# A change to a kernel

A Trainium2 kernel in raw Bass. Each change is traced through the code before it is run; then its result is given, and at the end why.

## The inputs

From the reference program:

~~~python
D_MODEL = 1024
BATCH = 1
SEQ = 1024
DEPTH = 1
DEC_BATCH = 8
DEC_SEQ = 8
PAST_LEN = 1024
PAGE_SIZE = 128
SB_HEADS = 8
SB_HEAD_DIM = 64
SB_WIDTH = SB_HEADS * SB_HEAD_DIM
Q_BLOCK = 128
SB_BIAS_INIT = -6.0
SSM_INNER = D_MODEL
SSM_HEAD_DIM = 64
SSM_HEADS = SSM_INNER // SSM_HEAD_DIM
SSM_GROUPS = 2
SSM_STATE = 128
CONV_WIDTH = 4
SSM_CHUNK = 128
CONV_DIM = SSM_INNER + 2 * SSM_GROUPS * SSM_STATE
PEER_HEADS = 8
PEER_KEYS = 128
PEER_EXPERTS = PEER_KEYS * PEER_KEYS
PEER_KEY_DIM = 256
PEER_TOPK = 16
PEER_TOKEN_BLOCK = 128
EPS = 1e-6
IN_SPLIT_SIZES = (SB_WIDTH, SB_WIDTH, SB_WIDTH, SSM_INNER, CONV_DIM, SSM_HEADS, D_MODEL, D_MODEL)
IN_PROJ_COLS = 3 * SB_WIDTH + SSM_INNER + CONV_DIM + SSM_HEADS + 2 * D_MODEL
kernel_name = 'hybrid_stickbreak_ssd_peer_decode_step'
~~~

The reference program's inputs, by name, type and shape:

~~~text
x_prompt: float32 [1, 1024, 1024]
x_sample: float32 [8, 8, 1024]
cache_k: float32 [1, 80, 128, 8, 64]
cache_v: float32 [1, 80, 128, 8, 64]
state_conv: float32 [1, 8, 3, 1536]
state_ssm: float32 [1, 8, 16, 64, 128]
page_table: int32 [8, 8]
c_prompt: float32 [1, 1024]
c_sample: float32 [8, 1024]
norm1_w: float32 [1, 1024]
norm2_w: float32 [1, 1024]
w_ada: float32 [1, 1024, 6144]
b_ada: float32 [1, 6144]
w_in: float32 [1, 1024, 6160]
sb_bias: float32 [1, 8]
conv_w: float32 [1, 4, 1536]
conv_b: float32 [1, 1536]
dt_bias: float32 [1, 16]
a_log: float32 [1, 16]
d_skip: float32 [1, 16]
ssm_norm_w: float32 [1, 1024]
w_br_attn: float32 [1, 512, 1024]
w_br_ssm: float32 [1, 1024, 1024]
w_out: float32 [1, 1024, 1024]
peer_w_query: float32 [1, 1024, 2048]
peer_keys1: float32 [1, 128, 128]
peer_keys2: float32 [1, 128, 128]
peer_u: float32 [1, 16384, 1024]
peer_v: float32 [1, 16384, 1024]
norm_f_w: float32 [1024]
~~~

## The kernel

This version passes the check below. Parts that the changes do not touch are left out, as marked.

~~~python
from contextlib import ExitStack, contextmanager
import numpy as np
import concourse.bass as bass
from concourse import mybir
ALU = mybir.AluOpType
ACT = mybir.ActivationFunctionType
AX = mybir.AxisListType
F32 = mybir.dt.float32
F16 = mybir.dt.float16
I32 = mybir.dt.int32
U32 = mybir.dt.uint32
P = 128
D = 1024
KC = D // P
SEQ = 1024
NSEQ = 8
LS = 8
TS = NSEQ * LS
T = SEQ + TS
# ... lines 20 to 23 left out
SH, SP_ = 16, 64
NG, NST = 2, 128
# ... lines 26 to 32 left out
TILES = SEQ // P
# ... lines 34 to 50 left out
CH_Q, CH_K, CH_Z, CH_X, CH_G = 0, 4, 8, 16, 28
NCH = 44
RING = 4
MOD_FIRST = 2 * KC
NMOD = 6 * KC
C_ONE, C_NEG, C_NTRI, C_TRI, C_STRICT, C_ID, C_IOTA, C_BTRI, C_BSTRICT, C_SEQ, C_PAIR, C_TOK, C_SIDE = (
    0, 128, 256, 384, 512, 640, 768, 896, 960, 1024, 1032, 1096, 1098)
NCONST = 1100
W_N1, W_N2, W_NF, W_SSM, W_DSKIP, W_BADA, W_SB, W_CB, W_CW, W_DTB, W_AL = (
    0, 8, 16, 24, 32, 40, 88, 96, 108, 156, 172)
NPAR = 188
class Chain:
    def __init__(self, eng, sem, passed=None):
        self.eng, self.sem, self.passed, self.base, self.n = eng, sem, passed, 0, 0
    def mark(self, ins):
        self.n += 1
        ins.then_inc(self.sem, 1)
        return self.base + self.n
    def wait(self, count):
        self.eng.wait_ge(self.sem, count)
    def link(self, ins):
        self.wait(self.mark(ins))
# ... lines 73 to 76 left out
    def turns(self, i, count, per):
        start = self.base + self.n
        self.base, self.n = i * per + start, 0
        yield
        assert self.n == per, (self.n, per)
        self.base, self.n = start + count * per, 0
# ... lines 83 to 103 left out
def build(nc, a):
    with ExitStack() as top:
        taken = []
        def sem(name):
            taken.append(nc.alloc_semaphore(name=name))
            return taken[-1]
        def keep(name, shape, dt=F32):
            return top.enter_context(nc.sbuf_tensor(name, shape, dt))
        s = dict(
            const=keep("const", [P, NCONST]),
            par=keep("par", [P, NPAR]),
            mod=keep("mod", [P, 48, 1 + NSEQ]),
            h_top=keep("h_top", [P, 1]),
            cond_act=keep("cond_act", [P, KC, 1 + NSEQ]),
            h=keep("h", [P, KC, T]),
            rstd=keep("rstd", [P, T]),
            gain=keep("gain", [P, KC, 1 + NSEQ]),
# ... lines 121 to 129 stand in the diff
                nc.clear_and_free_semaphores(taken)
                taken.clear()
                nc.all_engine_barrier()
# ... lines 133 to 139 stand in the diff
        a["g"] = nc.dram_tensor("tmp_g", (NK, P, TD), F32, kind="Internal").ap()
        a["g_rows"] = nc.dram_tensor("tmp_g_rows", (NK, P, ROW_W), F32, kind="Internal").ap()
        s["row_v"], s["row_g"] = keep("row_v", [P, NROWS], U32), keep("row_g", [P, NROWS], U32)
        s["row_gate"] = keep("row_gate", [P, NROWS])
        with nc.sbuf_tensor("h_parts", [P, 2, KC, T], F16) as s["h16"], \
                nc.sbuf_tensor("u_chunks", [P, 4, KC, P], F32) as s["u"], \
                nc.sbuf_tensor("u_parts", [P, 2, 4, KC, P], F16) as s["u16"]:
# ... lines 147 to 153 left out
class Norm:
    def __init__(self, nc, sem, name, src, squares, s, psum, chunks=KC, rstd=None):
        self.nc, self.src, self.sq, self.s, self.psum, self.chunks = nc, src, squares, s, psum, chunks
# ... lines 157 to 162 left out
    def squares(self, act, loaded=None):
# ... lines 164 to 194 left out
def modulated(dve, link, s, src, dst, norm_w, shift, scale, scaled):
# ... lines 196 to 205 left out
    own = dst[:, :, SEQ:T].rearrange("p k (s l) -> p k s l", l=LS)
# ... lines 207 to 215 left out
    def __init__(self, nc, ctx, sem, name, a, s, first, count, ring, spare, step=STEP, also=()):
        self.a, self.s, self.first, self.count, self.ring = a, s, first, count, ring
        self.step, self.also = step, also
        fresh = ring - len(spare)
        own = ctx.enter_context(nc.sbuf_tensor(name + "_sweep", [P, fresh, KC * P], F32)) if fresh else None
# ... lines 221 to 239 left out
        self.s, self.ps = s, psum
# ... lines 241 to 246 left out
        self.found, self.turned, self.powered, self.spread, self.ready = (
            sem("tops_found"), sem("tops_turned"), sem("powered"), sem("scales_spread"), sem("scales_ready"))
# ... lines 249 to 252 left out
    def spread_out(self, pe, c):
        pe.wait_ge(self.powered, c + 1)
        pe.matmul(self.ps[:, P:P + 2 * self.N], self.s["const"][0:self.ROWS, C_ONE:C_ONE + P],
                  self.diag[:, :, :], start=True, stop=True).then_inc(self.spread, 1)
# ... lines 257 to 264 left out
        ident = self.s["const"][0:self.ROWS, C_ID:C_ID + self.N].unsqueeze(1)
# ... lines 266 to 274 left out
        mm = pe.matmul(bank, left(x), right(y), start=first and x == 0 and y == 0, stop=last and x == 1)
# ... lines 276 to 292 left out
        ring = ctx.enter_context(nc.sbuf_tensor("ada_ring", [P, MOD_FIRST, KC, P], F32))
        cond = ctx.enter_context(nc.sbuf_tensor("cond", [P, KC, N], F32))
        rows = ctx.enter_context(nc.sbuf_tensor("mod_rows", [N, MOD_FIRST, P], F32))
        cond_act = s["cond_act"]
        mod_ps = ctx.enter_context(nc.psum_tensor("mod_ps", [N, GROUPS, 512], F32))
# ... lines 298 to 301 left out
        ada_in = [sem(f"ada_in{g}") for g in range(GROUPS)]
        cond_ready = sem("cond_ready")
        mod_summed, rows_ready, mod_turned = sem("mod_summed"), sem("mod_rows_ready"), sem("mod_turned")
# ... lines 305 to 365 left out
        def sb(name, shape):
            return ctx.enter_context(nc.sbuf_tensor(name, shape, F32))
        ring = sb("in_ring", [P, RING, KC, P])
# ... lines 369 to 379 left out
        state = sb("state", [P, 12, NSEQ, CW - 1])
        tail = sb("tail", [P, 12, 1 + NSEQ, CW - 1])
        ps = ctx.enter_context(nc.psum_tensor("in_ps", [P, 2 * NS, 512], F32))
# ... lines 383 to 403 left out
        sweep = Sweep(nc, ctx, sem, "proj", a, s, 0, SWEPT, 2, [s["rstd"][:, 0:KC * P]])
# ... lines 405 to 644 left out
                    dve.tensor_tensor(s["dt_tok"][0:n, t, :], ps_dt[0:n, 0:SH],
                                      s["par"][0:n, W_DTB:W_DTB + SH], ALU.add).then_inc(dt_taken, 1)
# ... lines 647 to 649 left out
def attend_phase(nc, a, s, sem):
    with ExitStack() as ctx:
        def sb(name, shape):
            return ctx.enter_context(nc.sbuf_tensor(name, shape, F32))
# ... lines 654 to 677 left out
        z_rows = sb("z_rows", [P, NPAGE * PAGE])
# ... lines 679 to 711 left out
        const = s["const"]
# ... lines 713 to 730 left out
        with nc.Block() as block:
# ... lines 732 to 741 left out
                def load(h, u):
                    row = h * HD if isinstance(h, int) else bass.ds(h * HD, HD)
                    rows = slice(row, row + HD) if isinstance(h, int) else row
                    sp.dma_start(q[:, u, :], q_rows[rows, 0:SEQ]).then_inc(qk_in[u], 16)
                    sp.dma_start(k[:, u, :], k_rows[rows, 0:SEQ]).then_inc(qk_in[u], 16)
# ... lines 747 to 1015 left out
                    dve.tensor_copy(bias, s["par"][:, bass.ds(i * 2 + (u + W_SB), 1)] if not isinstance(i, int) else
                                    s["par"][:, i * 2 + u + W_SB:i * 2 + u + W_SB + 1]).then_inc(bias_in_v, 1)
# ... lines 1018 to 1072 left out
            def _(act):
# ... lines 1074 to 1100 left out
                def take_past(i):
# ... lines 1102 to 1104 left out
                    for g in range(2):
                        rows = slice(g * HD, (g + 1) * HD)
                        to = o_s[rows, at, :].rearrange("p o (x e l) -> p (o x) e l", e=2, l=LS)
                        ins = act.copy(to, src[rows, :, :, g * LS:(g + 1) * LS])
                    ins.then_inc(s_o_taken, 1)
                def sample(i, u, n):
                    first = isinstance(i, int) and u == 0
# ... lines 1112 to 1129 left out
                def head(i, u):
# ... lines 1131 to 1149 left out
                    def take(half, after):
                        act.wait_ge(pv_done, base + after)
                        rows = slice(half * HD, (half + 1) * HD)
                        act.copy(out[rows, u, :], os_[rows, :]).then_inc(o_taken, 1)
# ... lines 1154 to 1165 left out
                    for half in range(2):
                        cols = slice(half * HALF, (half + 1) * HALF)
                        act.dma_start(a["o"][bass.ds(at, HD) if not isinstance(i, int) else slice(at, at + HD), cols],
                                      out[half * HD:(half + 1) * HD, u, :]).then_inc(o_out[u], 16)
# ... lines 1170 to 1172 left out
def ssd_phase(nc, a, s, sem):
    with ExitStack() as ctx:
        def sb(name, shape):
            return ctx.enter_context(nc.sbuf_tensor(name, shape, F32))
        def ps(name, cols):
# ... lines 1178 to 1208 stand in the diff
        h0_in, st_out = [sem(f"h0_in{u}") for u in range(2)], [sem(f"st_out{u}") for u in range(2)]
        last_out = sem("last_out")
        own_b, s_free = sem("own_b"), sem("s_free")
        const, par = s["const"], s["par"]
        ident = const[:, C_ID:C_ID + P]
        h0 = sb("h0", [P, 2, D])
        bseq = sb("bseq", [P, 2, NG, NST])
# ... lines 1216 to 1222 stand in the diff
        mod_turned = sem("mod_rest_turned")
        h1 = sb("h1", [P, 2, D])
        def heads(t, g):
            return t[:, g * PER_G:(g + 1) * PER_G, :]
# ... lines 1227 to 1250 stand in the diff
                    if q >= 2:
# ... lines 1252 to 1259 left out
                    sp.wait_ge(st_out[u], 16 * (NSEQ // 2))
# ... lines 1261 to 1327 stand in the diff
                    pe.matmul(y_ps[rows:rows + SP_, c * P:c * P + n], xdt[0:n, h, :], seg[0:n, h, 0:n],
                              start=(c % 4 == 0), stop=True, skip_group_check=True)
                for q in range(NSEQ):
                    pe.wait_ge(h0_in[q % 2], 16 * (q // 2 + 1))
                    for h in range(SH):
                        rows, c = (h % 2) * SP_, h // 2
# ... lines 1334 to 1336 left out
                    if q == NSEQ - 1:
                        mm.then_inc(y_done, 1)
# ... lines 1339 to 1344 left out
                    mm.then_inc(st_done, 1)
            @block.scalar
            def _(act):
                act.wait_ge(dta_done, 1)
                for x in (s["dt_tok"][:, 0:TILES, :], s["dt_tok"][0:TS, TILES, :]):
                    act.activation(x, x, ACT.Exp)
                act.activation(neg_a[:, :], par[:, W_AL:W_AL + SH], ACT.Exp).then_inc(dt_act, 1)
                act.wait_ge(dt_act, 1)
# ... lines 1353 to 1371 stand in the diff
                link = Chain(dve, chain)
                dve.sem_inc(taken, 2)
                link.mark(dve.memset(st[:, :], 0.0))
                dve.tensor_copy(dta[:, 0:TILES, :], s["dt_tok"][:, 0:TILES, :])
                link.link(dve.tensor_copy(dta[0:TS, TILES, :], s["dt_tok"][0:TS, TILES, :]))
                dve.tensor_scalar(s["dt_tok"][:, 0:TILES, :], dta[:, 0:TILES, :], CLAMP, None, ALU.min)
                dve.tensor_scalar(s["dt_tok"][0:TS, TILES, :], dta[0:TS, TILES, :], CLAMP, None,
                                  ALU.min).then_inc(dta_done, 1)
                dve.wait_ge(dt_act, 2)
                for rows, t in ((P, slice(0, TILES)), (TS, slice(TILES, TILES + 1))):
                    dt = s["dt_tok"][0:rows, t, :]
                    link.link(dve.tensor_tensor(dt, dt, dta[0:rows, t, :], ALU.max))
                    w = neg_a[0:rows, :].unsqueeze(1).to_broadcast([rows, t.stop - t.start, SH])
                    link.link(dve.scalar_tensor_tensor(dta[0:rows, t, :], dt, -1.0, w, ALU.mult, ALU.mult))
# ... lines 1386 to 1483 stand in the diff
                    slot = q % 2
                    if q >= 2:
                        dve.wait_ge(st_done, TILES + q - 1)
# ... lines 1487 to 1490 left out
                    link.link(dve.tensor_tensor(
                        h1[:, slot, :].rearrange("p (h k) -> p h k", k=SP_),
                        h0[:, slot, :].rearrange("p (h k) -> p h k", k=SP_),
                        growth[:, :, q].unsqueeze(2).to_broadcast([P, SH, SP_]), ALU.mult))
# ... lines 1495 to 1501 stand in the diff
        n = ap.shape[-1]
        dve.scalar_tensor_tensor(dst[:, t0:t0 + n], ap, gate[:, 0:1], dst[:, t0:t0 + n], ALU.mult, ALU.add)
    own = dst[:, SEQ:T].rearrange("p (q l) -> p q l", l=LS)
# ... lines 1505 to 1507 left out
def merge_phase(nc, a, s, sem):
    with ExitStack() as ctx:
        def sb(name, shape):
            return ctx.enter_context(nc.sbuf_tensor(name, shape, F32))
# ... lines 1512 to 1518 left out
        ps = ctx.enter_context(nc.psum_tensor("merge_ps", [P, 2 * NS, 512], F32))
        o_in = sem("o_in")
        br_in = [sem(f"br_in{u}") for u in range(2)]
# ... lines 1522 to 1528 stand in the diff
        rstds = [s["rstd"], sb("rstd_group", [P, T])]
# ... lines 1530 to 1532 left out
        norm = Norm(nc, sem, "norm2", x, y, s, ps)
        EACH = 5
        sweep = Sweep(nc, ctx, sem, "merge", a, s, SWEPT, NK - SWEPT, EACH, [], 2 * EACH, range(2 * EH))
        with nc.Block() as block:
# ... lines 1537 to 1540 left out
            def _(sp):
                sp.dma_start(o[:, :, :], a["o"].rearrange("(c p) t -> p c t", p=P)).then_inc(o_in, 16)
                def branch(m, u):
                    sp.dma_start(wa[:, u, :, :], a["w_attn"][m]).then_inc(br_in[u], 16)
                    sp.dma_start(wb[:, u, :, :], a["w_ssm"][m]).then_inc(br_in[u], 16)
                    sp.dma_start(gates[:, u, 0, :], a["proj"][m + CH_G]).then_inc(br_in[u], 16)
# ... lines 1547 to 1552 stand in the diff
                        branch(i * 2 + u, u)
# ... lines 1554 to 1564 left out
            def _(pe):
# ... lines 1566 to 1568 left out
                with pe.Fori(0, KC // 2) as i:
                    for u in range(2):
                        pe.wait_ge(br_in[u], (i + 1) * 64)
                        for j, (t0, n) in enumerate(SPLITS):
                            pe.wait_ge(banks_taken, i * (2 * NS) + u * NS + j + 1)
# ... lines 1574 to 1604 left out
            def _(dve):
                link = Chain(dve, chain)
                dve.sem_inc(mix_taken, 2)
                for g in range(NG):
                    group[g].vector(dve)
                    if g == 0:
                        dve.sem_inc(banks_taken, NS)
                    for c in range(g * HALF_C, (g + 1) * HALF_C):
                        ins = dve.scalar_tensor_tensor(y[:, c, :], y[:, c, :],
# ... lines 1614 to 1616 left out
                with dve.Fori(0, KC // 2) as i:
                    for u in range(2):
                        dve.wait_ge(br_in[u], (i + 1) * 64)
                        for j, (t0, n) in enumerate(SPLITS):
# ... lines 1621 to 1624 left out
                            ins = dve.tensor_tensor(hm, ps[:, NS + j, 0:n], gates[:, u, 1, t0:t0 + n], ALU.mult)
                            ins.then_inc(banks_taken, 1)
                            dve.wait_ge(banks_taken, i * (2 * NS) + u * NS + j + 1 + NS)
# ... lines 1628 to 1633 stand in the diff
                        dve.wait_ge(mix_done, i * (2 * NS) + (u + 1) * NS)
                        gate = s["mod"][:, bass.ds(m + 2 * KC, 1), :].rearrange("p o q -> p (o q)")
                        xm = x[:, bass.ds(m, 1), :].rearrange("p o t -> p (o t)")
                        src = [(t0, ps[:, u * NS + j, 0:min(n, SEQ - t0)]) for j, (t0, n) in enumerate(SPLITS)]
# ... lines 1638 to 1644 left out
def query_phase(nc, a, s, sem):
    with ExitStack() as ctx:
        def sb(name, shape, dt=F32):
            return ctx.enter_context(nc.sbuf_tensor(name, shape, dt))
# ... lines 1649 to 1829 left out
    def chunk(self, per=1, off=0, to=1):
# ... lines 1831 to 1834 left out
        def sb(name, shape, dt=F32):
            return ctx.enter_context(nc.sbuf_tensor(name, shape, dt))
# ... lines 1837 to 1868 left out
        ps = ctx.enter_context(nc.psum_tensor("dot_ps", [P, NS, 512], F32))
# ... lines 1870 to 1883 left out
        const, units = s["const"], s["units"]
# ... lines 1885 to 1902 left out
        PART = DENSE - 1
# ... lines 1904 to 2225 left out
                def keep_rows(t, first, parts):
                    dve.wait_ge(picked, t + 1)
                    one, two = spot[:, 0, :], spot[:, 1, :]
                    link.link(dve.tensor_copy(spot[:, 0:2, :], pick[:, 0:2, :]))
                    link.mark(dve.tensor_scalar(spot[:, 2, :], two, 2, 9, ALU.logical_shift_right,
                                                ALU.logical_shift_left))
                    link.link(dve.tensor_scalar(spot[:, 3, :], one, 2, None, ALU.logical_shift_left))
                    link.link(dve.tensor_tensor(spot[:, 2, :], spot[:, 2, :], spot[:, 3, :], ALU.bitwise_or))
                    link.link(dve.tensor_scalar(spot[:, 3, :], two, 3, None, ALU.bitwise_and))
                    link.link(dve.tensor_tensor(spot[:, 2, :], spot[:, 2, :], spot[:, 3, :], ALU.bitwise_or))
                    link.link(dve.scalar_tensor_tensor(place_f[:, :], pick[:, 1, :], float(NK), pick[:, 0, :],
                                                       ALU.mult, ALU.add))
                    link.link(dve.tensor_scalar(place_f[:, :], place_f[:, :], float(ROW_W),
                                                const[:, C_TOK + first:C_TOK + first + 1], ALU.mult, ALU.add))
                    for p0, p1, c0, c1, to in parts:
                        for dst, src in ((s["row_v"], spot[:, 2, :]), (s["row_g"], place_f[:, :]),
                                         (s["row_gate"], pick[:, 2, :])):
                            ins = dve.tensor_copy(dst[p0:p1, to:to + c1 - c0], src[p0:p1, c0:c1])
                    link.link(ins)
# ... lines 2245 to 2295 left out
        def sb(name, shape, dt=F32):
            return ctx.enter_context(nc.sbuf_tensor(name, shape, dt))
# ... lines 2298 to 2310 left out
        ps = ctx.enter_context(nc.psum_tensor("totals_ps", [P, BANKS + HELD, 512], F32))
# ... lines 2312 to 2346 left out
        def rounds(eng, turn, first=0):
# ... lines 2348 to 2372 left out
                def load_x():
                    for k in range(KC):
                        if k == 0:
                            sp.wait_ge(v_split, LAST * GRP)
                        if k == 3:
                            sp.wait_ge(a_split, LAST * GRP)
                        if k == 6:
                            sp.wait_ge(row_added, 1 + NROWS)
                        sp.dma_start(x_of(k), a["x_mid"][:, k, :]).then_inc(x_in, 16)
# ... lines 2382 to 2582 left out
        squares = ctx.enter_context(nc.sbuf_tensor("squares_end", [P, KC, T], F32))
        ps = ctx.enter_context(nc.psum_tensor("end_ps", [P, NS, 512], F32))
# ... lines 2585 to 2603 left out
                    dve.scalar_tensor_tensor(x[:, k, :], x[:, k, :], s["par"][:, W_NF + k:W_NF + k + 1],
                                             s["rstd"][:, :], ALU.mult, ALU.mult).then_inc(y_ready, 1)
# ... lines 2606 to 2622 left out
    par = np.concatenate([
        channels(i["norm1_w"][0]), channels(i["norm2_w"][0]), channels(i["norm_f_w"]),
        channels(i["ssm_norm_w"][0]), channels(np.repeat(i["d_skip"][0], SP_)), channels(i["b_ada"][0]),
        wide(i["sb_bias"][0]), channels(i["conv_b"][0]),
        i["conv_w"][0].reshape(CW, 12, P).transpose(2, 1, 0).reshape(P, 12 * CW),
        wide(i["dt_bias"][0]), wide(i["a_log"][0]),
# ... lines 2629 to 2678 left out
~~~

## The check

Each version is built for the chip and then run in the instruction-level simulator with its race detector on. The run must end, and the outputs must be finite and agree with the reference within bounds. A version can fail by a data race, a semaphore race, a deadlock, NaN or inf, wrong values, a read of memory that it has not written, or a refusal by the build. The simulator fills memory that was never written with NaN and refuses most reads of bytes that still belong to an earlier tile.

## Change 1, to the kernel above

~~~diff
--- before.py
+++ after.py
@@ -121,9 +121,9 @@
             u_tops=keep("u_tops", [P, NK + 2 * EH]),
             units=keep("units", [P, 8]),
         )
-        with nc.sbuf_tensor("x", [P, KC, T], F32) as s["x"], \
-                nc.sbuf_tensor("dt_tok", [P, TILES + 1, SH], F32) as s["dt_tok"]:
-            with nc.sbuf_tensor("squares", [P, KC, T], F32) as s["y"]:
+        with nc.sbuf_tensor("dt_tok", [P, TILES + 1, SH], F32) as s["dt_tok"]:
+            with nc.sbuf_tensor("x", [P, KC, T], F32) as s["x"], \
+                    nc.sbuf_tensor("squares", [P, KC, T], F32) as s["y"]:
                 ada_phase(nc, a, s, sem)
             with nc.sbuf_tensor("v_tok", [P, TILES + 1, AW], F32) as s["v_tok"]:
                 project_phase(nc, a, s, sem)
@@ -133,7 +133,8 @@
                 attend_phase(nc, a, s, sem)
             with nc.sbuf_tensor("y", [P, KC, T], F32) as s["y"]:
                 ssd_phase(nc, a, s, sem)
-                merge_phase(nc, a, s, sem)
+                with nc.sbuf_tensor("x_again", [P, KC, T], F32) as s["x"]:
+                    merge_phase(nc, a, s, sem)
         nc.clear_and_free_semaphores(taken)
         nc.all_engine_barrier()
         a["sc"] = nc.dram_tensor("tmp_sc", (TILES + 1, P, 2 * EH, NK), F32, kind="Internal").ap()
@@ -1178,31 +1179,31 @@
             return ctx.enter_context(nc.psum_tensor(name, [P, cols], F32))
         NX = CONV // P
         PER_G = SH // NG
-        xc = sb("xc", [P, 2, NX, P])
+        xc = sb("xc", [P, 3, NX, P])
         zc = sb("zc", [P, 2, KC, P])
         st = sb("st", [P, D])
         dta = sb("dta", [P, TILES + 1, SH])
         neg_a = sb("neg_a", [P, SH])
-        dt_c = sb("dt_c", [P, SH])
-        dta_c = sb("dta_c", [P, SH])
         acs = sb("acs", [P, SH])
         acs_all = sb("acs_all", [P, TILES, SH])
-        xdt = sb("xdt", [P, SH, SP_])
-        xend = sb("xend", [P, SH, SP_])
-        btok = sb("btok", [P, NG, NST])
+        xdt_ = sb("xdt", [P, 2, SH, SP_])
+        xend_ = sb("xend", [P, 2, SH, SP_])
+        btok_ = sb("btok", [P, 2, NG, NST])
         cbm = sb("cbm", [P, NG, P])
-        seg = sb("seg", [P, SH, P])
-        grow = sb("grow", [P, SH, P])
+        seg_ = sb("seg", [P, 2, SH, P])
+        grow_ = sb("grow", [P, 2, SH, P])
         end = sb("end", [P, SH])
-        decay = sb("decay", [P, SH])
-        xt_ps = ps("xt_ps", 1024)
-        bc_ps, acs_ps, ab_ps = ps("bc_ps", 512), ps("acs_ps", 512), ps("ab_ps", 2048)
-        y_ps, st_ps = xt_ps, ab_ps
-        in_ = [sem(f"ssd_in{u}") for u in range(2)]
-        dta_done, dt_ready, head_done, spread = sem("dta_done"), sem("dt_ready"), sem("head_done"), sem("spread")
-        seg_ready, grown, seg_exp, tail_in, y_done, st_done, taken = (
-            sem("seg_ready"), sem("grown"), sem("seg_exp"), sem("tail_in"), sem("y_done"), sem("st_done"),
-            sem("ssd_taken"))
+        decay_ = sb("decay", [P, 2, SH])
+        xt_ps, y_ps, ab_ps = ps("xt_ps", 1024), ps("y_ps", 1024), ps("ab_ps", 1024)
+        bc_ps, acs_ps = ps("bc_ps", 512), ps("acs_ps", 512)
+        st_ps = xt_ps
+        PART = SH // 4
+        xc_in, zc_in = [sem(f"ssd_x_in{r}") for r in range(3)], [sem(f"ssd_z_in{r}") for r in range(2)]
+        dta_done, spread, xt_done, bc_done = sem("dta_done"), sem("spread"), sem("xt_done"), sem("bc_done")
+        xdt_ready, cbm_ready, seg_part, st_taken = (
+            sem("xdt_ready"), sem("cbm_ready"), sem("seg_part"), sem("state_taken"))
+        grown, seg_exp, tail_in, y_done, st_done, taken = (
+            sem("grown"), sem("seg_exp"), sem("tail_in"), sem("y_done"), sem("st_done"), sem("ssd_taken"))
         b_ready, acs_done, dta_ready = sem("b_ready"), sem("acs_done"), sem("dta_ready")
         dt_act = sem("dt_act")
         chain = sem("ssd_chain")
@@ -1216,7 +1217,7 @@
         growth = sb("growth", [P, SH, NSEQ])
         ring = sb("ada_rest", [P, RING, KC, P])
         HALF_RING = RING // 2
-        mod_ps = acs_ps[0:1 + NSEQ, HALF_RING * P:2 * HALF_RING * P]
+        mod_ps = acs_ps[0:1 + NSEQ, :]
         mod_rows = s["h"][0:1 + NSEQ, :, :].rearrange("q k t -> q (k t)")[:, 0:(NMOD - MOD_FIRST) * P].rearrange(
             "q (c m) -> q c m", m=P)
         ada_in, mod_summed, mod_kept = sem("ada_rest_in"), sem("mod_rest_summed"), sem("mod_rest_kept")
@@ -1227,24 +1228,29 @@
         with nc.Block() as block:
             @block.sync
             def _(sp):
-                def load(chunk, u):
-                    cols = bass.ds(chunk * P, P)
-                    x_rows = a["proj"][CH_X:CH_X + NX].rearrange("c p t -> p c t")
-                    z_rows = a["proj"][CH_Z:CH_Z + KC].rearrange("c p t -> p c t")
-                    sp.dma_start(xc[:, u, :, :], x_rows[:, :, cols]).then_inc(in_[u], 16)
-                    sp.dma_start(zc[:, u, :, :], z_rows[:, :, cols]).then_inc(in_[u], 16)
-                with sp.Fori(0, TILES // 2) as i:
-                    for u in range(2):
-                        sp.wait_ge(taken, i * 2 + u + 1)
-                        load(i * 2 + u, u)
-                        sp.wait_ge(mod_summed, (i * 2 + u) * 2 + 2)
-                        src = a["w_ada"][bass.ds(i * (2 * RING) + (u * RING + MOD_FIRST), RING)]
-                        sp.dma_start(ring[:, :, :, :], src.rearrange("c p k m -> p c k m")).then_inc(ada_in, 16)
-                sp.wait_ge(taken, TILES + 1)
-                sp.dma_start(xc[:, 0, :, 0:TS],
-                             a["proj"][CH_X:CH_X + NX].rearrange("c p t -> p c t")[:, :, SEQ:T]).then_inc(in_[0], 16)
-                sp.dma_start(zc[:, 0, :, 0:TS],
-                             a["proj"][CH_Z:CH_Z + KC].rearrange("c p t -> p c t")[:, :, SEQ:T]).then_inc(in_[0], 16)
+                x_rows = a["proj"][CH_X:CH_X + NX].rearrange("c p t -> p c t")
+                z_rows = a["proj"][CH_Z:CH_Z + KC].rearrange("c p t -> p c t")
+                def load_x(c):
+                    cols = slice(c * P, min(T, (c + 1) * P))
+                    if c >= 3:
+                        sp.wait_ge(taken, c)
+                    sp.dma_start(xc[:, c % 3, :, 0:cols.stop - cols.start], x_rows[:, :, cols]).then_inc(xc_in[c % 3], 16)
+                def load_z(c):
+                    cols = slice(c * P, min(T, (c + 1) * P))
+                    if c >= 2:
+                        sp.wait_ge(taken, c + 1)
+                    sp.dma_start(zc[:, c % 2, :, 0:cols.stop - cols.start], z_rows[:, :, cols]).then_inc(zc_in[c % 2], 16)
+                for c in range(2):
+                    load_x(c)
+                for c in range(TILES + 1):
+                    if c < TILES:
+                        sp.wait_ge(mod_summed, c + 1)
+                        at = c * RING + MOD_FIRST
+                        sp.dma_start(ring[:, :, :, :],
+                                     a["w_ada"][at:at + RING].rearrange("c p k m -> p c k m")).then_inc(ada_in, 16)
+                    if c + 2 <= TILES:
+                        load_x(c + 2)
+                    load_z(c)
                 sp.wait_ge(taken, TILES + 2)
                 sp.dma_start(a["ssm_out"][0], st[:, :]).then_inc(last_out, 16)
                 for q in range(NSEQ):
@@ -1261,67 +1267,103 @@
                 sp.wait_ge(last_out, 16)
             @block.tensor
             def _(pe):
-                def first(chunk, n, u, tri, loads):
-                    x = xc[:, u, :, 0:n]
-                    pe.wait_ge(in_[u], loads)
-                    pe.wait_ge(taken, chunk + 2)
-                    for c in range(KC):
-                        mm = pe.transpose(xt_ps[0:n, c * P:(c + 1) * P], x[:, c, :], ident)
-                    mm.then_inc(head_done, 1)
+                def tri(n):
+                    return const[0:n, C_TRI:C_TRI + n] if n == P else const[0:n, C_BTRI:C_BTRI + n]
+                def transposed(c, n):
+                    pe.wait_ge(xc_in[c % 3], 16 * (c // 3 + 1))
+                    if c >= 2:
+                        pe.wait_ge(st_taken, c - 1)
+                    for k in range(KC):
+                        mm = pe.transpose(xt_ps[0:n, k * P:(k + 1) * P], xc[:, c % 3, k, 0:n], ident)
+                    mm.then_inc(xt_done, 1)
+                def both(c, n):
+                    if c >= 1:
+                        pe.wait_ge(b_ready, c)
+                        pe.wait_ge(cbm_ready, c)
                     for g in range(NG):
-                        pe.transpose(bc_ps[0:n, g * NST:(g + 1) * NST], x[:, KC + g, :], ident)
-                        mm = pe.matmul(bc_ps[0:n, 256 + g * P:256 + g * P + n], x[:, KC + g, :],
-                                       x[:, KC + NG + g, :], start=True, stop=True)
-                    mm.then_inc(head_done, 1)
-                    pe.wait_ge(dt_ready, chunk + 1)
-                    if n < P:
-                        pe.matmul(acs_ps[0:n, 0:SH], tri[0:n, 0:n], dta_c[0:n, :], start=True,
-                                  stop=True).then_inc(acs_done, 1)
-                    for h in range(SH):
-                        mm = pe.matmul(ab_ps[:, h * P:h * P + n], dta_c[0:n, h:h + 1].to_broadcast([n, P]),
-                                       tri[0:n, 0:n], start=True, stop=True)
-                        if h % 4 == 3:
-                            mm.then_inc(spread, 1)
-                def part_of_mod(chunk, half):
-                    pe.wait_ge(mod_kept, chunk * 2 + half + 1)
+                        b, ct = xc[:, c % 3, KC + g, 0:n], xc[:, c % 3, KC + NG + g, 0:n]
+                        pe.transpose(bc_ps[0:n, g * NST:(g + 1) * NST], b, ident)
+                        mm = pe.matmul(bc_ps[0:n, 256 + g * P:256 + g * P + n], b, ct, start=True, stop=True)
+                    mm.then_inc(bc_done, 1)
+                def spread_out(c, n, k):
+                    turn = c * 4 + k
+                    if turn >= 2:
+                        pe.wait_ge(grown, turn - 1)
+                        pe.wait_ge(seg_part, turn - 1)
+                    for m in range(PART):
+                        h = k * PART + m
+                        to = (k % 2) * 512 + m * P
+                        mm = pe.matmul(ab_ps[:, to:to + n], dta[0:n, c, h:h + 1].to_broadcast([n, P]), tri(n),
+                                       start=True, stop=True)
+                    mm.then_inc(spread, 1)
+                def results(c, heads_):
+                    if heads_[0] == 0:
+                        pe.wait_ge(tail_in, c + 1)
+                        pe.wait_ge(taken, c + 2)
+                        if c >= 1:
+                            pe.wait_ge(st_taken, c)
+                    r = c % 2
+                    for h in heads_:
+                        rows, k = (h % 2) * SP_, h // 2
+                        out = y_ps[rows:rows + SP_, k * P:(k + 1) * P]
+                        pe.matmul(out, xdt_[:, r, h, :], seg_[:, r, h, :], start=True, stop=False)
+                        mm = pe.matmul(out, st[:, h * SP_:(h + 1) * SP_], grow_[:, r, h, :], start=False, stop=True)
+                    if heads_[-1] == SH - 1:
+                        mm.then_inc(y_done, 1)
+                def state(c):
+                    if c + 1 < TILES:
+                        pe.wait_ge(xdt_ready, c + 2)
+                    for g in range(NG):
+                        mm = pe.matmul(st_ps[:, g * 512:(g + 1) * 512], btok_[:, c % 2, g, :],
+                                       heads(xend_[:, c % 2], g), start=True, stop=True)
+                    mm.then_inc(st_done, 1)
+                def part_of_mod(c, half):
+                    if half == 0:
+                        pe.wait_ge(ada_in, c * 16 + 16)
+                        pe.wait_ge(mod_kept, c + 1)
+                    own = slice(half * HALF_RING, (half + 1) * HALF_RING)
                     for k in range(KC):
-                        mm = pe.matmul(mod_ps, s["cond_act"][:, k, :],
-                                       ring[:, half * HALF_RING:(half + 1) * HALF_RING, k, :],
+                        mm = pe.matmul(mod_ps[:, own.start * P:own.stop * P], s["cond_act"][:, k, :], ring[:, own, k, :],
                                        start=(k == 0), stop=(k == KC - 1), skip_group_check=True)
-                    mm.then_inc(mod_summed, 1)
-                pe.sem_inc(mod_summed, 2)
+                    if half == 1:
+                        mm.then_inc(mod_summed, 1)
+                pe.sem_inc(mod_summed, 1)
                 pe.wait_ge(dta_ready, 1)
                 pe.matmul(acs_ps[:, 0:TILES * SH], const[:, C_TRI:C_TRI + P], dta[:, 0:TILES, :], start=True,
                           stop=True).then_inc(acs_done, 1)
-                with pe.Fori(0, TILES // 2) as i:
-                    for u in range(2):
-                        chunk = i * 2 + u
-                        first(chunk, P, u, const[:, C_TRI:C_TRI + P], (i + 1) * 32)
-                        pe.wait_ge(ada_in, chunk * 16 + 16)
-                        pe.wait_ge(seg_ready, chunk + 1)
-                        part_of_mod(chunk, 0)
-                        pe.wait_ge(tail_in, chunk + 1)
-                        for h in range(SH):
-                            rows, c = (h % 2) * SP_, h // 2
-                            out = y_ps[rows:rows + SP_, c * P:(c + 1) * P]
-                            pe.matmul(out, xdt[:, h, :], seg[:, h, :], start=True, stop=False)
-                            mm = pe.matmul(out, st[:, h * SP_:(h + 1) * SP_], grow[:, h, :], start=False, stop=True)
-                        mm.then_inc(y_done, 1)
-                        for g in range(NG):
-                            mm = pe.matmul(st_ps[:, g * 512:(g + 1) * 512], btok[:, g, :], heads(xend, g),
-                                           start=True, stop=True)
-                        mm.then_inc(st_done, 1)
-                        part_of_mod(chunk, 1)
-                n = TS
-                pe.wait_ge(mod_kept, TILES * 2 + 1)
+                transposed(0, P)
+                both(0, P)
+                for k in range(4):
+                    spread_out(0, P, k)
+                for c in range(TILES):
+                    if c + 1 < TILES:
+                        transposed(c + 1, P)
+                        both(c + 1, P)
+                        spread_out(c + 1, P, 0)
+                        spread_out(c + 1, P, 1)
+                    results(c, range(0, SH // 2))
+                    if c + 1 < TILES:
+                        spread_out(c + 1, P, 2)
+                        spread_out(c + 1, P, 3)
+                    results(c, range(SH // 2, SH))
+                    state(c)
+                    part_of_mod(c, 0)
+                    part_of_mod(c, 1)
+                pe.wait_ge(mod_kept, TILES + 1)
                 turned = y_ps[:, 0:(NMOD - MOD_FIRST) * (1 + NSEQ)].rearrange("p (c q) -> p c q", q=1 + NSEQ)
                 pe.wait_ge(taken, TILES + 2)
                 for c in range(NMOD - MOD_FIRST):
                     mm = pe.transpose(turned[:, c, :], mod_rows[:, c, :],
                                       const[0:1 + NSEQ, C_ID:C_ID + 1 + NSEQ])
                 mm.then_inc(mod_turned, 1)
-                pe.wait_ge(mod_kept, TILES * 2 + 2)
-                first(TILES, n, 0, const[:, C_BTRI:C_BTRI + TS], TILES // 2 * 32 + 32)
+                pe.wait_ge(mod_kept, TILES + 2)
+                n = TS
+                transposed(TILES, n)
+                both(TILES, n)
+                pe.matmul(acs_ps[0:n, 0:SH], tri(n), dta[0:n, TILES, :], start=True, stop=True).then_inc(acs_done, 1)
+                for k in range(4):
+                    spread_out(TILES, n, k)
+                xdt, seg, grow, xend, btok = (x[:, 0] for x in (xdt_, seg_, grow_, xend_, btok_))
                 pe.wait_ge(tail_in, TILES + 1)
                 for h in range(SH):
                     rows, c = (h % 2) * SP_, h // 2
@@ -1353,19 +1395,22 @@
                 act.activation(s["dt_tok"][:, 0:TILES, :], s["dt_tok"][:, 0:TILES, :], ACT.Ln, bias=1.0)
                 act.activation(s["dt_tok"][0:TS, TILES, :], s["dt_tok"][0:TS, TILES, :], ACT.Ln,
                                bias=1.0).then_inc(dt_act, 1)
-                def middle(chunk, n):
-                    act.wait_ge(head_done, chunk * 2 + 2)
-                    act.copy(btok[0:n, :, :],
+                def middle(c, n):
+                    r = c % 2
+                    act.wait_ge(bc_done, c + 1)
+                    if c >= 2:
+                        act.wait_ge(st_done, c - 1)
+                    act.copy(btok_[0:n, r, :, :],
                              bc_ps[0:n, 0:256].rearrange("p (g k) -> p g k", g=NG)).then_inc(b_ready, 1)
-                    for b in range(4):
-                        act.wait_ge(spread, chunk * 4 + b + 1)
-                        src = ab_ps[:, b * 512:(b + 1) * 512].rearrange("p (h i) -> p h i", i=P)
-                        act.activation(grow[:, b * 4:(b + 1) * 4, 0:n], src[:, :, 0:n], ACT.Exp).then_inc(grown, 1)
-                    act.wait_ge(seg_ready, chunk + 1)
-                    act.activation(seg[0:n, :, 0:n], seg[0:n, :, 0:n], ACT.Exp).then_inc(seg_exp, 1)
-                with act.Fori(0, TILES // 2) as i:
-                    for u in range(2):
-                        middle(i * 2 + u, P)
+                    for k in range(4):
+                        act.wait_ge(spread, c * 4 + k + 1)
+                        src = ab_ps[:, (k % 2) * 512:(k % 2 + 1) * 512].rearrange("p (h i) -> p h i", i=P)
+                        act.activation(grow_[:, r, k * PART:(k + 1) * PART, 0:n], src[:, :, 0:n],
+                                       ACT.Exp).then_inc(grown, 1)
+                    act.wait_ge(seg_part, c * 4 + 4)
+                    act.activation(seg_[0:n, r, :, 0:n], seg_[0:n, r, :, 0:n], ACT.Exp).then_inc(seg_exp, 1)
+                for c in range(TILES):
+                    middle(c, P)
                 middle(TILES, TS)
             @block.vector
             def _(dve):
@@ -1386,98 +1431,107 @@
                 dve.sem_inc(dta_ready, 1)
                 dve.wait_ge(acs_done, 1)
                 link.link(dve.tensor_copy(acs_all[:, :, :].rearrange("p c h -> p (c h)"), acs_ps[:, 0:TILES * SH]))
-                def start(chunk, n, u, tri):
-                    at = bass.ds(chunk, 1) if not isinstance(chunk, int) else slice(chunk, chunk + 1)
-                    dve.tensor_copy(dt_c[0:n, :], s["dt_tok"][0:n, at, :].rearrange("p o h -> p (o h)"))
-                    dve.tensor_copy(dta_c[0:n, :],
-                                    dta[0:n, at, :].rearrange("p o h -> p (o h)")).then_inc(dt_ready, 1)
-                    dve.wait_ge(dt_ready, chunk + 1)
-                    dve.wait_ge(head_done, chunk * 2 + 1)
+                def start(c, n):
+                    r = c % 2
+                    tri = const[0:n, C_TRI:C_TRI + n] if n == P else const[0:n, C_BTRI:C_BTRI + n]
+                    dve.wait_ge(xt_done, c + 1)
+                    if c >= 1:
+                        dve.wait_ge(tail_in, c)
                     for g in range(NG):
-                        link.mark(dve.tensor_tensor(
-                            heads(xdt, g)[0:n],
+                        ins = dve.tensor_tensor(
+                            heads(xdt_[:, r], g)[0:n],
                             xt_ps[0:n, g * 512:(g + 1) * 512].rearrange("p (h k) -> p h k", k=SP_),
-                            dt_c[0:n, g * PER_G:(g + 1) * PER_G].unsqueeze(2).to_broadcast([n, PER_G, SP_]),
-                            ALU.mult))
-                    dve.wait_ge(b_ready, chunk + 1)
+                            s["dt_tok"][0:n, c, g * PER_G:(g + 1) * PER_G].unsqueeze(2).to_broadcast([n, PER_G, SP_]),
+                            ALU.mult)
+                    ins.then_inc(xdt_ready, 1)
+                    dve.wait_ge(b_ready, c + 1)
                     cb = bc_ps[0:n, 256:512].rearrange("p (g i) -> p g i", g=NG)[:, :, 0:n]
-                    link.mark(dve.tensor_tensor(cbm[0:n, :, 0:n], cb,
-                                                tri[0:n, 0:n].unsqueeze(1).to_broadcast([n, NG, n]), ALU.mult))
+                    dve.tensor_tensor(cbm[0:n, :, 0:n], cb, tri.unsqueeze(1).to_broadcast([n, NG, n]),
+                                      ALU.mult).then_inc(cbm_ready, 1)
                     if n < P:
                         dve.wait_ge(acs_done, 2)
                         link.link(dve.tensor_copy(acs[0:n, :], acs_ps[0:n, 0:SH]))
-                    else:
-                        link.link(dve.tensor_copy(acs[:, :], acs_all[:, at, :].rearrange("p o h -> p (o h)")))
-                    for h in range(SH):
-                        if h % 4 == 0:
-                            dve.wait_ge(grown, chunk * 4 + h // 4 + 1)
-                        ins = dve.tensor_scalar(seg[0:n, h, 0:n], ab_ps[0:n, h * P:h * P + n], acs[0:n, h:h + 1],
-                                                0.0, ALU.subtract, ALU.min)
-                    ins.then_inc(seg_ready, 1)
-                def scale(chunk, n, u):
+                    for k in range(4):
+                        dve.wait_ge(grown, c * 4 + k + 1)
+                        for m in range(PART):
+                            h, at = k * PART + m, (k % 2) * 512 + m * P
+                            lead = acs[0:n, h:h + 1] if n < P else acs_all[:, c, h:h + 1]
+                            ins = dve.tensor_scalar(seg_[0:n, r, h, 0:n], ab_ps[0:n, at:at + n], lead, 0.0,
+                                                    ALU.subtract, ALU.min)
+                        ins.then_inc(seg_part, 1)
+                def scale(c, n):
+                    r = c % 2
+                    grow = grow_[:, r]
                     if n == P:
-                        link.link(dve.tensor_copy(decay[:, :], grow[:, :, P - 1]))
+                        link.link(dve.tensor_copy(decay_[:, r, :], grow[:, :, P - 1]))
                     else:
                         own = grow[:, :, 0:n].rearrange("p h (q l) -> p h q l", l=LS)[:, :, :, LS - 1]
                         link.link(dve.tensor_copy(growth[:, :, :], own))
                     for g in range(NG):
-                        ct = xc[:, u, KC + NG + g, 0:n].unsqueeze(1).to_broadcast([P, PER_G, n])
+                        ct = xc[:, c % 3, KC + NG + g, 0:n].unsqueeze(1).to_broadcast([P, PER_G, n])
                         x = heads(grow, g)[:, :, 0:n]
-                        link.mark(dve.tensor_tensor(x, x, ct, ALU.mult))
-                    dve.wait_ge(seg_exp, chunk + 1)
-                def kernel_(n):
+                        dve.tensor_tensor(x, x, ct, ALU.mult)
+                    dve.wait_ge(seg_exp, c + 1)
+                def kernel_(c, n):
+                    dve.wait_ge(cbm_ready, c + 1)
                     for g in range(NG):
-                        x = heads(seg, g)[0:n, :, 0:n]
-                        link.mark(dve.tensor_tensor(
-                            x, x, cbm[0:n, g, 0:n].unsqueeze(1).to_broadcast([n, PER_G, n]), ALU.mult))
-                def close(chunk, t, n, u):
+                        x = heads(seg_[:, c % 2], g)[0:n, :, 0:n]
+                        dve.tensor_tensor(x, x, cbm[0:n, g, 0:n].unsqueeze(1).to_broadcast([n, PER_G, n]), ALU.mult)
+                def close(c, t, n):
+                    dve.wait_ge(zc_in[c % 2], 16 * (c // 2 + 1))
                     y = s["y"][:, :, t]
-                    for c in range(KC):
-                        ins = dve.scalar_tensor_tensor(y[:, c, :], xc[:, u, c, 0:n],
-                                                       par[:, W_DSKIP + c:W_DSKIP + c + 1],
-                                                       y_ps[:, c * P:c * P + n], ALU.mult, ALU.add)
+                    for k in range(KC):
+                        ins = dve.scalar_tensor_tensor(y[:, k, :], xc[:, c % 3, k, 0:n],
+                                                       par[:, W_DSKIP + k:W_DSKIP + k + 1],
+                                                       y_ps[:, k * P:k * P + n], ALU.mult, ALU.add)
                     link.link(ins)
-                    dve.tensor_tensor(y, y, zc[:, u, :, 0:n], ALU.mult).then_inc(taken, 1)
-                def keep_rows(chunk, half):
-                    dve.wait_ge(mod_summed, chunk * 2 + half + 3)
-                    dve.tensor_copy(mod_rows[:, bass.ds(chunk * RING + half * HALF_RING, HALF_RING), :],
+                    dve.tensor_tensor(y, y, zc[:, c % 2, :, 0:n], ALU.mult).then_inc(taken, 1)
+                def keep_rows(c):
+                    dve.wait_ge(mod_summed, c + 2)
+                    dve.tensor_copy(mod_rows[:, c * RING:(c + 1) * RING, :],
                                     mod_ps.rearrange("q (c m) -> q c m", m=P)).then_inc(mod_kept, 1)
+                def prepare(c):
+                    r = c % 2
+                    start(c, P)
+                    scale(c, P)
+                    link.link(dve.tensor_copy(end[:, :], seg_[:, r, :, P - 1]))
+                    kernel_(c, P)
+                    dve.wait_ge(xdt_ready, c + 1)
+                    dve.tensor_tensor(xend_[:, r, :, :], xdt_[:, r, :, :],
+                                      end[:, :].unsqueeze(2).to_broadcast([P, SH, SP_]),
+                                      ALU.mult).then_inc(tail_in, 1)
+                def finish(c):
+                    dve.wait_ge(y_done, c + 1)
+                    st3 = st[:, :].rearrange("p (h k) -> p h k", k=SP_)
+                    link.link(dve.tensor_tensor(st3, st3, decay_[:, c % 2, :].unsqueeze(2).to_broadcast([P, SH, SP_]),
+                                                ALU.mult))
+                    dve.wait_ge(st_done, c + 1)
+                    dve.tensor_tensor(st[:, :], st[:, :], st_ps[:, :], ALU.add).then_inc(st_taken, 1)
+                    close(c, slice(c * P, (c + 1) * P), P)
+                    keep_rows(c)
                 dve.sem_inc(mod_kept, 1)
-                with dve.Fori(0, TILES // 2) as i, link.turns(i, TILES // 2, 2 * 14):
-                    for u in range(2):
-                        chunk = i * 2 + u
-                        start(chunk, P, u, const[:, C_TRI:C_TRI + P])
-                        scale(chunk, P, u)
-                        keep_rows(chunk, 0)
-                        link.link(dve.tensor_copy(end[:, :], seg[:, :, P - 1]))
-                        kernel_(P)
-                        dve.tensor_tensor(xend[:, :, :], xdt[:, :, :],
-                                          end[:, :].unsqueeze(2).to_broadcast([P, SH, SP_]),
-                                          ALU.mult).then_inc(tail_in, 1)
-                        dve.wait_ge(st_done, chunk + 1)
-                        st3 = st[:, :].rearrange("p (h k) -> p h k", k=SP_)
-                        link.link(dve.tensor_tensor(st3, st3,
-                                                    decay[:, :].unsqueeze(2).to_broadcast([P, SH, SP_]), ALU.mult))
-                        dve.wait_ge(y_done, chunk + 1)
-                        ins = dve.tensor_tensor(st[:, 0:512], st[:, 0:512], st_ps[:, 0:512], ALU.add)
-                        link.mark(ins)
-                        link.mark(dve.tensor_tensor(st[:, 512:], st[:, 512:], st_ps[:, 512:1024], ALU.add))
-                        keep_rows(chunk, 1)
-                        close(chunk, bass.ds(chunk * P, P), P, u)
+                prepare(0)
+                for c in range(TILES):
+                    if c >= 1:
+                        finish(c - 1)
+                    if c + 1 < TILES:
+                        prepare(c + 1)
+                finish(TILES - 1)
+                xdt, seg, grow, xend, btok = (x[:, 0] for x in (xdt_, seg_, grow_, xend_, btok_))
                 n = TS
                 dve.wait_ge(mod_turned, 1)
                 offset = s["par"][:, W_BADA + MOD_FIRST:W_BADA + NMOD].unsqueeze(2)
                 dve.tensor_tensor(s["mod"][:, MOD_FIRST:NMOD, :],
                                   y_ps[:, 0:(NMOD - MOD_FIRST) * (1 + NSEQ)].rearrange("p (c q) -> p c q", q=1 + NSEQ),
                                   offset.to_broadcast([P, NMOD - MOD_FIRST, 1 + NSEQ]), ALU.add).then_inc(mod_kept, 1)
-                start(TILES, n, 0, const[:, C_BTRI:C_BTRI + TS])
-                scale(TILES, n, 0)
+                start(TILES, n)
+                scale(TILES, n)
                 last = seg[0:n, :, 0:n].rearrange("p h (q l) -> p h q l", l=LS)[:, :, :, LS - 1]
                 pick = h1[0:n, 0, 0:SH * NSEQ].rearrange("p (h q) -> p h q", q=NSEQ)
                 mask = const[0:n, C_SEQ:C_SEQ + NSEQ]
                 link.link(dve.tensor_tensor(pick, last, mask.unsqueeze(1).to_broadcast([n, SH, NSEQ]), ALU.mult))
                 link.link(dve.tensor_reduce(end[0:n, :], pick, AX.X, ALU.add))
-                kernel_(n)
+                kernel_(TILES, n)
                 dve.tensor_tensor(xend[0:n, :, :], xdt[0:n, :, :],
                                   end[0:n, :].unsqueeze(2).to_broadcast([n, SH, SP_]), ALU.mult).then_inc(tail_in, 1)
                 for q in range(NSEQ):
@@ -1495,7 +1549,7 @@
                     dve.wait_ge(st_done, TILES + q + 1)
                     dve.tensor_tensor(h1[:, slot, :], h1[:, slot, :], st_ps[:, 0:1024], ALU.add).then_inc(s_free, 1)
                 dve.wait_ge(y_done, TILES + 1)
-                close(TILES, slice(SEQ, T), n, 0)
+                close(TILES, slice(SEQ, T), n)
                 dve.wait_ge(taken, TILES + 3)
 def add_gated(dve, link, dst, gate, src, src_sample, spare):
     for t0, ap in src:
@@ -1522,7 +1576,7 @@
         out_in = [sem(f"out_in{u}") for u in range(2)]
         y_ready, br_done, br_taken, parted = sem("y_ready"), sem("br_done"), sem("br_taken"), sem("parted")
         mix_done, mix_taken, x_out, h_scaled = sem("mix_done"), sem("mix_taken"), sem("x_out"), sem("h2_scaled")
-        banks_taken = sem("banks_taken")
+        banks_taken, x_back = sem("banks_taken"), sem("x_back")
         chain = sem("merge_chain")
         y, h, x = s["y"], s["h"], s["x"]
         HALF_C = KC // NG
@@ -1547,6 +1601,7 @@
                     sp.dma_start(gates[:, u, 1, :], a["proj"][m + (CH_G + KC)]).then_inc(br_in[u], 16)
                 for u in range(2):
                     branch(u, u)
+                sp.dma_start(x[:, :, :], a["x"]).then_inc(x_back, 16)
                 with sp.Fori(1, KC // 2) as i:
                     for u in range(2):
                         sp.wait_ge(br_taken, (i - 1) * (2 * NS) + (u + 1) * NS)
@@ -1628,6 +1683,7 @@
                             dve.tensor_tensor(hm, hm, part[:, j, 0:n], ALU.add).then_inc(br_taken, 1)
                         for k in range(EACH):
                             sweep.vector(dve, i, EACH * u + k)
+                dve.wait_ge(x_back, 16)
                 with dve.Fori(0, KC // 2) as i, link.turns(i, KC // 2, 2):
                     for u in range(2):
                         m = i * 2 + u
~~~

### Trace

1. Hunks in order.
- Build: `x` now lives only around `ada_phase`; `dt_tok` is outermost; `x_again` is opened around `merge_phase`.
- SSD buffers: `xc` gets 3 slots; `xdt_`, `xend_`, `btok_`, `seg_`, `grow_`, `decay_` get 2; `dt_c`, `dta_c` go. PSUM is recut, with `st_ps = xt_ps`. Semaphores are renamed or added.
- `mod_ps` becomes all of `acs_ps[0:9]`.
- SP: unrolled loads `load_x`, `load_z` and the ring.
- PE: software pipeline over chunks.
- ACT: `middle` per chunk, with two `ab_ps` banks.
- DVE: `prepare`/`finish`, and a tail on slot 0.
- Merge: `x_back`, a reload of `x` from `a["x"]`, and one DVE wait.

2. Space. PSUM: 1024+1024+1024+512+512 = 4096 fp32, or 16384 B, exactly eight banks. SBUF growth in SSD: xc 6144, xdt 4096, xend 4096, btok 1024, seg 8192, grow 8192, decay 64, less 128 = 31680 B. The departed `x` frees 8·1088·4 = 34816 B, so SSD uses less than before. Merge holds the same set as before.

3. Input slots. `taken` starts at 2 and `close(c)` makes it c+3. `load_x(c)` waits for c, hence for `close(c-3)`, the last user of that slot. `load_z(c)` waits for c+1, hence for `close(c-2)`. For chunk 8: x slot 2 received loads 2, 5, 8, and the wait is 16·(8//3+1)=48. z slot 0 received 0, 2, 4, 6, 8, and the wait is 80. Each semaphore has one load in flight, which the Trainium skill's DMA page asks for. The widths are 128, then 64.

4. Ring and modulation. `mod_summed` starts at 1, and part c ends at c+2. SP trip c waits for c+1; `keep_rows(c)` waits for c+2. `mod_kept` starts at 1 after the linked copy of `acs_ps`, and part c waits for c+1. After eight chunks it is 9 = TILES+1; the modulation add makes it 10, which PE awaits before the tail `acs_ps` write. Does the second half's `start` damage the first half? It clears bits, not data (the Trainium skill's PSUM page), and the first sum is already complete.

5. `ab_ps`, bank k%2. Turn t waits for `grown` and `seg_part` at t-1, which are the counts left by turn t-2. DVE reads the bank only after `grown` c·4+k+1, so ACT and DVE never share it. Turns 0 and 1 start fresh. Turn 4c+6 needs `seg_part` 4c+5, from `prepare(c+1)`.

6. `xt_ps` shared with the state sums. `transposed(1)` has no `st_taken` wait; could it overwrite chunk 0 before DVE reads it? Before it, PE runs `spread_out(0, P, 2)`, which waits for `seg_part` 1. DVE increments that after both `xdt` products in its FIFO. The page on PSUM calls the VectorE queue strict FIFO, and `cbm` waits for `b_ready` as well, so the read has finished. For c=4: `transposed(4)` waits for `st_taken` 3, so state 2 has been added; `state(3)` waits for `xdt_ready` 5, so chunk 4 has been read. For `transposed(8)` the wait of 7 looks short of state 7. PE has already passed `taken` 10, which is `close(7)`, behind that add.

7. `bc_ps`: `both(c)` waits for `b_ready` and `cbm_ready` c. DVE's `cb` read waits for `b_ready` c+1, after ACT's read. `y_ps`: `results(c)` waits for `taken` c+2, which is `close(c-1)`. The second half uses the other bank under the same wait.

8. Deadlock at c=1. PE: `transposed(2)` needs `st_taken` 1, from `finish(0)`, which needs `y_done` 1 and `st_done` 1, both issued in trip 0. `finish(0)` also needs zc 0 and `mod_summed` 2; part 0 is in trip 0 and its ring load needs only the initial 1. `state(0)` needs `xdt_ready` 2, from `prepare(1)`, which precedes `finish(0)` and needs PE's turns 4 to 7. Turns 6 and 7 follow the first half of `results(0)`, which needs `tail_in` 1 and `taken` 2. No cycle. At trip 7 there is no next chunk and `state(7)` skips its wait. DVE runs `finish(6)` in its trip 7, then `finish(7)`; PE's trip 7 needs `taken` 9 = `close(6)`. This closes. xc 8 needs `taken` 8 = `close(5)`.

9. Two-slot reuse. `prepare(c+1)` writes `xdt_`, `xend_`, `seg_` and `decay_` after `finish(c-1)`, which waited for `y_done` c and `st_done` c. ACT writes `btok_` for chunk c after `st_done` c-1, which is state c-2. ACT writes `grow_` for c+1 after spread 4c+5, which PE completes after `results(c-1)`; that followed `tail_in` c and therefore DVE's in-place work there.

10. DVE dependencies. The Vector page warns that its drain does not make a read-after-write safe. `xend_` reading `xdt_` has `dve.wait_ge(xdt_ready, c + 1)`. `cbm` has `cbm_ready`. `end` and `decay_` are linked. The state multiply is linked before the add. The multiply of the next `finish` follows `y_done`, whose PE side awaited `st_taken`. `cbm` and `end` are single; the `tail_in` wait in `start` covers their old readers. In the tail, `xdt` to `xend` has several links between.

11. Tail names. PE and DVE rebind `xdt, seg, grow, xend, btok` to slot 0, and chunk 8 has r=0. ACT writes slot 0. `close(8)` uses xc slot 2 and z slot 0. Tail `st_ps` writes follow `tail_in` 9, so `xt_ps` was read. `taken` ends at 11 = TILES+3. `dta[0:n, TILES, :]` was ready by `dta_ready`. The tail lines of PE and DVE that are not printed keep their counts: `st_done` is 8 after the chunks, as before.

12. Values. `acs_all[:, c, h:h+1]` replaces a copy of the same column. `results(c)` reads the state before `finish(c)` changes it, and `st_taken` c orders the previous update. The first and last chunk get the same arithmetic as before.

13. Merge. Who writes `x_again` before its first read? The single DMA, and `dve.wait_ge(x_back, 16)` precedes the loop over `xm`. Its bytes were SSD buffers; SP ended SSD with waits on `st_out` and `last_out`, and each phase is its own Block. The definition of `a["x"]` and any use of `x` in the projection are on left-out lines; the printed lines show no use between `ada_phase` and merge. Merge adds a gated branch onto `x`, consistent with the unmodified residual.

14. Weighing. Nothing printed fails. The riskiest access is `transposed(1)` over `xt_ps`, closed by the `seg_part` wait in `spread_out`. The remaining doubt is the unseen users of `x`. The forecast is a pass.

Verdict before the run: it passes the check (chance of passing: 80 in 100).

### Result

The version passed the check. It also gave the right result on a Trainium2 chip.

## Why change 1 passed

A near version failed with a data race:

~~~text
PsumBankConflict: PSUM bank conflict (core 0): Activation READ(bc_ps) and the earlier DVE READ(bc_ps) both use PSUM bank 6, partitions 0-31, and nothing orders them: the earlier instruction is DVE instruction #915 and engine Activation is only synchronized with DVE instructions through #911.
Prior Instruction I-10844 : DVE TensorTensor wait:S[bc_done]>=1 out=[dt.float32@cbm_set:[[256, 128], [1, 256]]] in=[dt.float32@bc_ps_set+256:[[512, 128], [1, 256]], dt.float32@const_set+384:[[1100, 128], [0, 2], [1, 128]]] op=AluOpType.mult  update:S[cbm_ready]++1
[cut]
~~~

From that version to this one:

~~~diff
--- before.py
+++ after.py
@@ -1436,4 +1436,6 @@
                     tri = const[0:n, C_TRI:C_TRI + n] if n == P else const[0:n, C_BTRI:C_BTRI + n]
                     dve.wait_ge(xt_done, c + 1)
+                    if c >= 1:
+                        dve.wait_ge(tail_in, c)
                     for g in range(NG):
                         ins = dve.tensor_tensor(
@@ -1443,5 +1445,5 @@
                             ALU.mult)
                     ins.then_inc(xdt_ready, 1)
-                    dve.wait_ge(bc_done, c + 1)
+                    dve.wait_ge(b_ready, c + 1)
                     cb = bc_ps[0:n, 256:512].rearrange("p (g i) -> p g i", g=NG)[:, :, 0:n]
                     dve.tensor_tensor(cbm[0:n, :, 0:n], cb, tri.unsqueeze(1).to_broadcast([n, NG, n]),
@@ -1451,5 +1453,5 @@
                         link.link(dve.tensor_copy(acs[0:n, :], acs_ps[0:n, 0:SH]))
                     for k in range(4):
-                        dve.wait_ge(spread, c * 4 + k + 1)
+                        dve.wait_ge(grown, c * 4 + k + 1)
                         for m in range(PART):
                             h, at = k * PART + m, (k % 2) * 512 + m * P
@@ -1461,5 +1463,4 @@
                     r = c % 2
                     grow = grow_[:, r]
-                    dve.wait_ge(grown, c * 4 + 4)
                     if n == P:
                         link.link(dve.tensor_copy(decay_[:, r, :], grow[:, :, P - 1]))
~~~

The easiest place to break is a PSUM bank that ScalarE and VectorE both read. `bc_ps` is one 512-column bank: `act.copy(btok_[0:n, r, :, :], ...)` reads columns 0 to 255, and the `cbm` product reads from 256. `dve.wait_ge(b_ready, c + 1)` puts the VectorE read after the copy. `both` waits for `b_ready` and `cbm_ready`, so neither reader meets the next chunk's writes.

The near version had `dve.wait_ge(bc_done, c + 1)` there. Both engines then waited only for the TensorE increment. The message names the pair: DVE TensorTensor I-10844 with `S[bc_done]>=1`, writing `cbm`, against Activation READ(bc_ps) in bank 6. The Activation side is likely the `btok_` copy. The columns are disjoint, but the rule is per bank. The message states it, and the Trainium skill's page on PSUM agrees, reads against reads included.

`ab_ps` has the same shape. The near version waited for `spread`; this one waits for `grown`, after ScalarE's exponential, before `seg_` is formed. No message names that pair. The k = 3 wait already reaches c·4+4, so the near version's later `grown` wait could go. The old kernel had both protections, in `dve.wait_ge(b_ready, chunk + 1)` and its `grown` wait.

The added `tail_in` wait orders each chunk's start behind the previous `xend_` product; no run isolates it.

The trace in hindsight. The forecast was right. Step 7 decided the `bc_ps` case by placing the `cb` read behind `b_ready` c+1, "after ACT's read"; step 5 did the same for `ab_ps` with `grown`. Those are places the near version had open. Step 14 instead ranked `transposed(1)` over `xt_ps` as riskiest, which is a judgement and has its closing wait in `spread_out`. The pass settles the doubt in step 13, which rested on left-out lines, about users of `x` between `ada_phase` and merge and about `a["x"]`: the check accepts the reload. The separate chip result was also right.

To carry over. When a pipeline rewrite renames or moves semaphores, check each PSUM bank that both ScalarE and VectorE read for a wait by one engine on the other's read; both waiting for the TensorE producer leaves the two reads unordered, even on disjoint columns.
